# Two-layer trunk: gated recurrence, windowed attention and seven-product feed-forward layers

A Trainium2 kernel in Tile, and a series of changes to it. Each change is traced through the code, then its result is given.

The kernel runs a gated recurrent mixer and a windowed attention mixer over 1024 tokens, each followed by a layer norm, a feed-forward layer and a second layer norm. Most large products split each fp32 operand into a high and a low part, and `mm3` issues three matmuls for them. The down projection cuts activations (`gd`) and weights into two-by-two blocks: `Down.operands` forms seven factor pairs in the order `ORDER = [1, 2, 5, 6, 7, 3, 4]`, and `evacuate` adds the seven products into four quarters of `Y`. The weight combinations are computed earlier, while the recurrent heads are processed, by `slot_begin` and `lay`, which borrow rows of `Y` and store the sums in `bsd`. `Order` places instructions in program order, and the framework derives every semaphore wait from the tile accesses.

## The inputs

The reference program's inputs, by name, type and shape:

~~~text
x: float32 [1, 1024, 1024]
hgrn_w_in: float32 [1, 1024, 4096]
hgrn_lb_logits: float32 [2, 1024]
hgrn_gnorm_w: float32 [1, 128]
hgrn_w_out: float32 [1, 1024, 1024]
swa_w_q: float32 [1, 1024, 1024]
swa_sinks: float32 [1, 16]
swa_w_out: float32 [1, 1024, 1024]
shared_w_kv: float32 [1024, 512]
rel_bias: float32 [32, 16]
ffn_w_in: float32 [2, 1024, 5632]
ffn_conv_w: float32 [2, 3, 5632]
ffn_conv_b: float32 [2, 5632]
ffn_w_out: float32 [2, 2816, 1024]
ln_mix_g: float32 [2, 1024]
ln_mix_b: float32 [2, 1024]
ln_ffn_g: float32 [2, 1024]
ln_ffn_b: float32 [2, 1024]
~~~

## The kernel

This version passes the check below. Parts that the changes do not touch are left out, as marked.

~~~python
from contextlib import ExitStack, nullcontext
import numpy as np
import concourse.bass as bass
import concourse.tile as tile
from concourse import mybir
from concourse._compat import with_exitstack
from concourse.masks import make_identity
F32 = mybir.dt.float32
F32R = mybir.dt.float32r
U8 = mybir.dt.uint8
AF = mybir.ActivationFunctionType
ALU = mybir.AluOpType
P = 128
S = 1024
D = 1024
NB = S // P
KC = D // P
BL = 32
NH = 8
FF = 2816
NF = FF // P
ALPHA = float(4.0 ** 0.25)
LN_EPS = 1e-5
RMS_EPS = 1e-6
FAR = 3.0e38
BUCKETS = (list(range(16)) + [16] * 3 + [17] * 2 + [18] * 3 + [19] * 3 + [20] * 4 + [21] * 4
           + [22] * 5 + [23] * 6 + [24] * 6 + [25] * 7 + [26] * 8 + [27] * 10 + [28] * 10
           + [29] * 12 + [30] * 14 + [31] * 15)
def constant_arrays():
# ... lines 30 to 34 left out
    parts = [bs == bt, pair(1), pair(2) & (bs % 4 == 0), pair(2) & (bs % 4 == 1)] + [pair(1 << i) for i in range(2, 5)]
    for i, part in enumerate(parts):
        masks[:, i * BL:(i + 1) * BL] = part
    masks[:, 7 * BL:] = t > s
# ... lines 39 to 45 left out
class Order:
    def __init__(self):
        self.t = 0.0
        self.v = 0.0
        self.fill = None
        self.chains = []
    def vec(self, us, lag=0.2):
        self.v = max(self.v, self.t + lag) + us
    def behind(self, us, least):
        return max(self.v - self.t + us, least)
    def spawn(self, gen, delay=0.0):
        task = [self.t + delay, gen]
        self.chains.append(task)
        return task
    def step(self, task):
        try:
            wait = next(task[1])
# ... lines 63 to 66 left out
    def later(self, delay, make):
        def one():
            make()
            yield 0.0
        return self.spawn(one(), delay)
    def tick(self):
        for task in sorted(self.chains, key=lambda k: k[0]):
            if task[0] <= self.t:
                self.step(task)
        while self.fill and self.v < self.t + 1.5 and self.fill():
            pass
    def finish(self, tasks):
        for task in tasks:
            while task[1] is not None:
                self.step(task)
@with_exitstack
def trunk(ctx: ExitStack, tc: tile.TileContext, a: dict, out: bass.AP):
    nc = tc.nc
    PS = bass.MemoryType.PSUM
    od = Order()
    EN = mybir.EngineType
    cp = ctx.enter_context(tc.tile_pool(name="cp", bufs=1))
    sm = ctx.enter_context(tc.tile_pool(name="sm", bufs=2))
    sp = ctx.enter_context(tc.tile_pool(name="sp", bufs=1))
    mmp = ctx.enter_context(tc.tile_pool(name="mmp", bufs=4, space=PS))
    axp = ctx.enter_context(tc.tile_pool(name="axp", bufs=2, space=PS))
    drp = ctx.enter_context(tc.tile_pool(name="drp", bufs=1, space=bass.MemoryType.DRAM))
    ident = cp.tile([P, P], F32, name="ident")
    nhalf = cp.tile([P, 1], F32, name="nhalf")
    par = cp.tile([P, 17], F32, name="par")
    cwt = cp.tile([P, 2, 4, 2 * NF], F32, name="cwt")
    lbt = cp.tile([P, 2, NH], F32, name="lbt")
    msk = cp.tile([P, 7 * BL + P], U8, name="msk")
    edge = cp.tile([P, 120], F32, name="edge")
    T = cp.tile([P, 2, KC, S], F32R, name="T")
    Y = cp.tile([P, 8, D], F32, name="Y")
    HL = cp.tile([P, 12, 1024], F32R, name="HL")
    rim = sp.tile([P, 32], F32, name="rim")
    h2d = drp.tile([P, 8, D], F32, name="h2d")
    ynd = drp.tile([P, 8, D], F32, name="ynd")
    gd = drp.tile([P, NF, S], F32, name="gd")
    rbd = drp.tile([16, 2 * P], F32, name="rbd")
    gd1 = drp.tile([2, D], F32, name="gd1")
    nc.gpsimd.dma_start(gd1, a["ln_mix_g"])
    bsd = [drp.tile([P, FF // 256, 2, D], F32, name=f"bsd{l}") for l in range(2)]
    def psmm():
        return mmp.tile([P, 512], F32, name="psmm")
    def psax():
        return axp.tile([P, 1024], F32, name="psax")
    def urgent():
        return tc.high_priority(offset=300)
    ring = {"hl": 4, "raw": 0}
    tail = {}
    def raw_tail(pool):
        tail["raw"] = [pool.tile([P, 1024], F32, name=f"raw{i}") for i in range(3)]
    def hl_at(i):
        return HL[:, 2 * i:2 * i + 2, :]
    def load(loads):
        raw = tail["raw"][ring["raw"] % 3]
        ring["raw"] += 1
        for view, src in loads(raw):
            nc.sync.dma_start(view, src)
        return raw
    def low_part(lo, src, hi, eng):
        make = lambda e: e.tensor_tensor(lo, src, hi.bitcast(F32), op=ALU.subtract)
        if isinstance(eng, list):
# ... lines 133 to 135 left out
    def split_into(hl, raw, eng=None):
        nc.scalar.copy(hl[:, 0], raw)
        low_part(hl[:, 1], raw, hl[:, 0], eng)
        return hl
    def split_raw(raw, eng=None):
        ring["hl"] += 1
        return split_into(hl_at((ring["hl"] - 1) % 6), raw, eng)
    def unit(loads, eng=None):
        return split_raw(load(loads), eng)
    def col_unit(w, c0, eng=None):
        wv = w.rearrange("(kc p) c -> p kc c", p=P)
        hl = unit(lambda r: [(r.rearrange("p (k c) -> p k c", k=KC), wv[:, :, c0:c0 + P])], eng)
        return hl.rearrange("p h (k c) -> p h k c", k=KC)
    def mm3(ps, st, mv, start, stop, n=512):
        nc.tensor.matmul(ps, st(0), mv(0), start=start, stop=False)
        nc.tensor.matmul(ps, st(0), mv(1), start=False, stop=False)
        nc.tensor.matmul(ps, st(1), mv(0), start=False, stop=stop)
        od.t += 3 * n / 2365.0
    def mm32(ps, lhsT, rhs, start=True, stop=True, cost=0.218, **kw):
        nc.tensor.matmul(ps, lhsT, rhs, start=start, stop=stop, **kw)
        od.t += cost
    def tr(ps, src):
        nc.tensor.transpose(ps, src, ident)
        od.t += 0.109
    def proj_T(hl, half, ps):
        for kc in range(KC):
            mm3(ps, lambda i: hl[:, i, kc, :], lambda i: T[:, i, kc, half * 512:(half + 1) * 512],
                kc == 0, kc == KC - 1)
            od.tick()
    def proj_tok(us, tp, ps):
        for i in range(2):
            for kc in range(KC):
                mm3(ps[:, i * 256:(i + 1) * 256], lambda j: T[:, j, kc, (2 * tp + i) * P:(2 * tp + i + 1) * P],
                    lambda j: us[kc // 4][:, j, kc % 4, :], kc == 0, kc == KC - 1, n=256)
                od.tick()
    def split(hi, lo, src, eng=None):
        nc.scalar.copy(hi, src)
        return low_part(lo, src, hi, eng)
    def split_scaled(hi, lo, src, scale):
        nc.scalar.activation(hi, src, AF.Copy, scale=scale)
        nc.vector.scalar_tensor_tensor(lo, src, scale, hi.bitcast(F32), op0=ALU.mult, op1=ALU.subtract)
    half_stats = {}
    def ln_half(tb, i):
        if tb not in half_stats:
            half_stats[tb] = sm.tile([P, 2, 6], F32, name="st", bufs=8)
        nc.vector.bn_stats(half_stats[tb][:, i, :], Y[:, tb, i * 512:(i + 1) * 512])
    def ln_stats(tb):
        st = half_stats.pop(tb)
        mv = sm.tile([P, 2], F32, name="mv")
        rs = sm.tile([P, 1], F32, name="rs")
# ... lines 186 to 188 left out
        return mv, rs
    def ln_affine(tb, rows, dst, n=1):
        y = Y[:, tb, :]
        mv, rs = ln_stats(tb)
        parts = [slice(h * D // n, (h + 1) * D // n) for h in range(n)]
        for hs in parts:
            nc.vector.scalar_tensor_tensor(y[:, hs], y[:, hs], mv[:, 0:1], rows[0][:, hs],
                                           op0=ALU.subtract, op1=ALU.mult)
        for hs in parts:
            nc.vector.scalar_tensor_tensor(y[:, hs], y[:, hs], rs, rows[1][:, hs], op0=ALU.mult, op1=ALU.add)
            nc.sync.dma_start(dst(hs), y[:, hs])
    def turn_block(tb, spread):
# ... lines 201 to 204 left out
        split(T[:, 0, :, ts], T[:, 1, :, ts], ps.rearrange("p (k t) -> p k t", k=KC))
    def quarters(to, rows):
        for q in range(4):
            nc.sync.dma_start(to[q * 32:(q + 1) * 32].rearrange("p (b d) -> p b d", b=rows.shape[0] // 32),
                              rows[:, q * 256:(q + 1) * 256].rearrange("(b t) d -> t b d", t=32))
    def turn_squares(src, turned):
        nc.vector.transpose(turned.rearrange("p (k b t) -> p b k t", k=KC, b=4),
                            src.rearrange("p (b d k) -> p b k d", b=4, k=KC))
        od.vec(2.2)
    def split_turned(tb, turned):
        ts = slice(tb * P, (tb + 1) * P)
        split(T[:, 0, :, ts], T[:, 1, :, ts], turned.rearrange("p (k t) -> p k t", k=KC))
        od.vec(1.2)
# ... lines 218 to 227 left out
    def row_tiles(tiles, g, b):
        for r, v in zip(tiles, (g, b)):
            nc.sync.dma_start(r, bass.AP(tensor=v.tensor, offset=v.offset, ap=[[0, P], [1, D]]))
        return tiles
    def Y_to_T(h0, h1, t0, t1, eng=None):
        ts = slice(t0 * P, t1 * P)
        split(T[:, 0, h0:h1, ts], T[:, 1, h0:h1, ts], Y[:, h0:h1, ts], eng)
    def out_loads(rows, dh, kcs):
        return lambda r: [(r.rearrange("p (k c) -> p k c", c=512)[p0:p0 + n, i, :], src[:, dh * 512:(dh + 1) * 512])
                          for i, kc in enumerate(kcs) for p0, n, src in rows(kc)]
    def out_unit(rows, u, eng=None):
        hl = unit(out_loads(rows, 0, (2 * u, 2 * u + 1)), eng)
        return [hl[:, :, :512], hl[:, :, 512:]]
    def out_late(us, rows, u, TX):
        raw = load(out_loads(rows, 1, (2 * u, 2 * u + 1)))
        home = TX[:, u // 2].rearrange("p h k n -> p (h k n)")[:, u % 2 * 2048:(u % 2 + 1) * 2048]
        pair = home.rearrange("p (b h n) -> p h b n", b=2, h=2)
        split(pair[:, 0], pair[:, 1], raw.rearrange("p (b n) -> p b n", b=2))
        for b in range(2):
            us.append(home[:, b * 1024:(b + 1) * 1024].rearrange("p (h n) -> p h n", h=2))
    def out_part(ps, us, tb, kcs, first=0, last=KC - 1):
        for kc in kcs:
            mm3(ps, lambda j: T[:, j, kc, tb * P:(tb + 1) * P], lambda j: us[kc][:, j, :], kc == first, kc == last)
            od.tick()
    def out_proj(us, begun, rows, resid, ff, ln):
        tasks, late = [], []
        for tb in range(NB):
# ... lines 255 to 283 left out
    def piece(j):
        t = HL[:, j, :] if j < 12 else tail["R"][:, j - 12, :]
        return t.rearrange("p (h n) -> p h n", h=2)
    class Up:
        def __init__(self, l, pool, rx):
            self.l, self.rx = l, rx
            self.wv = a["ffn_w_in"][l].rearrange("(kc p) c -> p kc c", p=P)
            self.TX = pool.tile([P, 3, 2, 4, 512], F32R, name="TX")
            self.W, self.raw, self.pieces = {}, {}, 0
        def row_loads(self):
            l, b = self.l, a["ln_mix_b"]
            self.rows = HL[:, 7, :].bitcast(F32), self.rx[1]
            nc.sync.dma_start(self.rows[0], bass.AP(tensor=gd1.tensor, offset=gd1.offset + l * D, ap=[[0, P], [1, D]]))
            nc.sync.dma_start(self.rows[1], bass.AP(tensor=b.tensor, offset=b.offset + l * D, ap=[[0, P], [1, D]]))
# ... lines 298 to 329 left out
        def weights(self, fc):
            self.weight_load(fc)
            self.weight_sums(fc)
# ... lines 333 to 360 left out
        def product(self, p, fc, ps):
            TX = self.TX
# ... lines 363 to 407 left out
        def run(self, ready, down):
# ... lines 409 to 428 left out
            for fc in range(2, NF):
                if fc > 2:
                    self.weights(fc)
                for p in (1, 2, 6, 7, 4, 5, 3):
                    self.collect(p, fc, self.product(p, fc, banks[n % 8]))
                    n += 1
                    if fc == NF - 1 and p in (1, 6, 4):
                        down.ahead.append(down.operands(0, len(down.ahead)))
    class Down:
        H = NF // 2
        ORDER = [1, 2, 5, 6, 7, 3, 4]
        def __init__(self, l, raw):
            self.last = l == 1
            self.w, self.sums, self.tasks, self.ahead = a["ffn_w_out"][l], bsd[l], [], []
            self.raw = list(raw)
        def begin(self, pool, banks):
            self.banks = banks
            self.R = pool.tile([P, 2, self.H, 512], F32, name="R")
            n = len(self.ahead) % 3
            self.raw = self.raw[:3 - n] + [pool.tile([P, 1024], F32, name="rd")] + self.raw[3 - n:]
        def block_a(self, dst, k, ar, ac):
            nc.sync.dma_start(dst, gd[:, ac * self.H + k, ar * 512:(ar + 1) * 512])
        def block_b(self, dst, k, br, bc):
            f0 = (br * self.H + k) * P
            nc.sync.dma_start(dst, self.w[f0:f0 + P, bc * 512:(bc + 1) * 512])
        def sum_b(self, dst, k, t):
            i, j = {1: (0, 0), 3: (0, 1), 4: (1, 0), 2: (1, 1)}[t]
            nc.sync.dma_start(dst, self.sums[:, k, i, j * 512:(j + 1) * 512])
        def operands(self, i, k):
            p = self.ORDER[i]
            R = self.R[:, :, k, :] if i > 1 else None
            x = self.raw[0].rearrange("p (b n) -> p b n", b=2)
            self.raw = self.raw[1:] + self.raw[:1]
            if p == 1:
                self.block_a(x[:, 0], k, 0, 0)
                self.block_b(x[:, 1], k, 0, 0)
            elif p == 2:
                self.block_a(x[:, 0], k, 0, 1)
                self.block_b(x[:, 1], k, 1, 0)
            elif p == 5:
                self.block_a(R[:, 0], k, 1, 0)
                self.block_a(x[:, 0], k, 1, 1)
                self.sum_b(R[:, 1], k, 1)
                tt(R[:, 0], R[:, 0], x[:, 0], op=add)
                x = R
            elif p == 6:
                self.block_a(x[:, 0], k, 0, 0)
                self.sum_b(R[:, 1], k, 2)
                tt(R[:, 0], R[:, 0], x[:, 0], op=sub)
                x = R
            elif p == 7:
                self.block_a(x[:, 0], k, 1, 1)
                self.sum_b(x[:, 1], k, 3)
                tt(x[:, 0], x[:, 0], R[:, 0], op=sub)
            elif p == 3:
                self.block_a(x[:, 0], k, 0, 1)
                self.block_b(x[:, 1], k, 1, 1)
                tt(x[:, 0], x[:, 0], R[:, 0], op=sub)
            else:
                self.block_a(x[:, 0], k, 1, 1)
                self.sum_b(x[:, 1], k, 4)
            slots = {3: [10, 11, 12, 13, 14, 2, 7, 8, 9, 0, 1], 4: [6, 3, 4, 5, 2, 0, 1, 6, 3, 4, 5]}
            j = slots[p][k] if p in slots and not self.last else (i * self.H + k) % 15
            j = (j + 4) % 7 if j < 7 else j
            if j < 6:
                hl = hl_at(j)
            elif j == 6:
                hl = tail["R"][:, :2, :]
            else:
                hl = T[:, (j - 7) // 4, (j - 7) % 4 * 2:(j - 7) % 4 * 2 + 2, :]
            hl = hl.rearrange("p h (b n) -> p h b n", b=2)
            split(hl[:, 0], hl[:, 1], x)
            return hl
        def evacuate(self, p, tb, ps, ln):
            lo, hi = [Y[:, t, :].rearrange("p (h n) -> p h n", h=2) for t in (tb, tb + 4)]
            both = ps.unsqueeze(1).to_broadcast([P, 2, 512])
            if p == 1:
                for y in (lo, hi):
                    nc.vector.scalar_tensor_tensor(y, y, ALPHA, both, op0=ALU.mult, op1=ALU.add)
            elif p in (6, 7):
                tt(hi, hi, both, op=add)
            for y in {2: [lo[:, 0]], 5: [lo[:, 1], hi[:, 1]], 6: [lo[:, 1]], 3: [lo[:, 1]], 4: [hi[:, 0]]}.get(p, []):
                tt(y, y, ps, op=add)
            if p in (2, 3, 4, 7):
                ln_half(tb if p in (2, 3) else tb + 4, 0 if p in (2, 4) else 1)
            if p in (3, 4):
                task = ln(tb if p == 3 else tb + 4, self)
                if task is not None:
                    self.tasks.append(od.spawn(task))
        def product(self, i, ln):
            p, H = self.ORDER[i], self.H
            banks = self.banks[i % 2]
            hls, late = dict(enumerate(self.ahead)) if i == 0 else {}, H - (4 if p == 4 or self.last and p == 3 else 5)
            if self.last and p == 4:
                late = 0
            held = []
            steps = [(k, tb) for k in range(late) for tb in range(4)]
            for k, tb in steps + [(k, tb) for tb in range(4) for k in range(late, H)]:
                if k not in hls:
                    hls[k] = self.operands(i, k)
# ... lines 529 to 532 left out
                if k == H - 1:
                    if i < 2:
                        self.later.append(lambda p=p, tb=tb: self.evacuate(p, tb, banks[tb], ln))
                    elif p == 6 or self.last and p == 3:
                        held.append(tb)
                        if tb > 1:
                            self.evacuate(p, held.pop(0), banks[tb - 2], ln)
                    else:
                        self.evacuate(p, tb, banks[tb], ln)
# ... lines 542 to 557 left out
        def free_rows(self, j):
            return self.R[:, 0, 2 * j:2 * j + 2, :].rearrange("p a n -> p (a n)")
# ... lines 560 to 562 left out
    hgrn_pool = tc.tile_pool(name="hp", bufs=1, reuse_waits="tile")
    with tc.tile_pool(name="t", bufs=1, reuse_waits="tile") as raws, hgrn_pool as hp:
        raw_tail(raws)
        def ig_load(h, u):
            return load(lambda r: [(r.rearrange("p (k g c) -> p k g c", k=4, g=2)[:, :, g, :],
                                    w_iv[:, 4 * u:4 * u + 4, (2 + g) * D + h * P:(2 + g) * D + (h + 1) * P])
                                   for g in range(2)])
        def ig_split(raw, eng=None):
            return split_raw(raw, eng).rearrange("p h (k c) -> p h k c", k=4)
        def qf_load(h, g):
            c0 = g * D + h * P
            return load(lambda r: [(r.rearrange("p (k c) -> p k c", k=KC), w_iv[:, :, c0:c0 + P])])
        def qf_split(raw, eng=None):
            return split_raw(raw, eng).rearrange("p h (k c) -> p h k c", k=KC)
        VG = {-1: hp.tile([P, NB, 2, P], F32, name="VG", bufs=2)}
        values_in, soon, gated = [-1], [], {}
        def values(h, tb, ps):
# ... lines 580 to 586 left out
            if tb % 2:
                G = VG[h][:, tb - 1:tb + 1, 1, :]
                sg = hp.tile([P, 2, P], F32, name="sg")
# ... lines 590 to 602 left out
        def ig_block(h, us, tp, ahead=None):
            if tp == 0:
                VG[h] = hp.tile([P, NB, 2, P], F32, name="VG", bufs=2)
# ... lines 606 to 610 left out
            for tb in () if ahead else (2 * tp, 2 * tp + 1):
# ... lines 612 to 620 left out
                od.tick()
        def soon_all(left=0):
            while len(soon) > left:
                od.finish([soon.pop(0)])
# ... lines 625 to 655 left out
        one = hp.tile([P, P], F32, name="one")
        nc.gpsimd.memset(one, 1.0)
        A = hp.tile([P, NB, P], F32, name="A")
        nc.gpsimd.memset(A, 0.0)
        Ab = hp.tile([P, NB, BL], F32, name="Ab")
        nc.gpsimd.memset(Ab, 0.0)
        with tc.tile_pool(name="ep", bufs=1, reuse_waits="tile") as ep:
            pr = ep.tile([17, P], F32, name="pr")
            def x_load(tb):
                nc.sync.dma_start(Y[:, tb, :], x[tb * P:(tb + 1) * P, :])
# ... lines 666 to 673 left out
            def x_pair(tb):
                yield 0.0
                turn_block(tb, False)
                yield 0.5
                turn_block(tb + 1, False)
            warm = sm.tile([P, 1], F32, name="warm")
            mf = hp.tile([P, 7 * BL + P], F32, name="kd")
            nc.gpsimd.dma_start(pr[:16, :], a["hgrn_lb_logits"].rearrange("r (k p) -> (r k) p", p=P))
            nc.gpsimd.dma_start(pr[16:17, :], a["hgrn_gnorm_w"])
            with tc.manual_schedule(engines={EN.PE, EN.SP, EN.Activation, EN.DVE}):
# ... lines 684 to 690 left out
                lm = ep.tile([P, NH], F32, name="lm")
                le = ep.tile([P, 2, NH], F32, name="le")
# ... lines 693 to 741 left out
        def conv_params():
            yield 330.0
            for l in range(2):
                crs = []
                for k in range(2):
                    crs.append(hp.tile([88, P], F32, name="cr", bufs=2))
# ... lines 748 to 758 left out
            rb = hp.tile([32, 16], F32, name="rb")
            nc.scalar.dma_start(rb, a["rel_bias"])
            oh = hp.tile([32, 2 * P], F32, name="oh")
# ... lines 762 to 765 left out
            rl = hp.tile([16, 2 * P], F32, name="rl")
# ... lines 767 to 770 left out
        def qf(h, weights):
            qs = hp.tile([P, S], F32, name="qs")
            fg = hp.tile([P, S], F32, name="fg")
            kp = hp.tile([P, S], F32, name="kp", bufs=2)
            for half in range(2):
                ts = slice(half * 512, (half + 1) * 512)
                ps = psmm()
                proj_T(weights["f"], half, ps)
                nc.scalar.activation(fg[:, ts], ps, AF.Sigmoid)
                nc.scalar.activation(fg[:, ts], fg[:, ts], AF.Identity, bias=lbt[:, 0, h:h + 1],
                                     scale=lbt[:, 1, h:h + 1])
                nc.scalar.activation(kp[:, ts], fg[:, ts], AF.Identity, bias=one[:, 0:1], scale=-1.0)
                yield
                ps = psmm()
                proj_T(weights["q"], half, ps)
                nc.scalar.activation(qs[:, ts], ps, AF.Sigmoid)
                def query(ts=ts, ps=ps):
                    nc.vector.tensor_tensor(qs[:, ts], qs[:, ts], ps, op=ALU.mult)
                    od.vec(0.7)
                if half == 0:
                    soon.append(od.later(1.2, query))
                else:
                    query()
                yield
            weights["out"] = qs, fg, kp
        def recur(h, qs, fg, kp):
            qp = hp.tile([P, S], F32, name="qp")
            tot = hp.tile([P, S], F32, name="tot")
            def column_sums(ps, r, n):
                rv = r.rearrange("p (c b t) -> p c b t", b=P // BL, t=n)
                for b in range(P // BL):
                    mm32(ps[b * BL:(b + 1) * BL], one[:, :BL], rv[:, :, b, :], cost=ps.shape[1] / 2400.0,
                         tile_position=(0, b * BL))
            def place(dst, mi, src, view=lambda t: t):
                mask = view(msk[:, mi * BL:(mi + 1) * BL])
                nc.vector.copy_predicated(dst, mask.unsqueeze(1).to_broadcast(list(dst.shape)), src)
                od.vec(0.4)
            def second(v, m):
                return v.rearrange("p c (b u m) -> p c b u m", u=2, m=m)[:, :, :, 1, :]
            def scores(i, pv, K, Q):
# ... lines 811 to 823 left out
                return put
            def blocks(i, pv, K, Q):
                m = 1 << i
                for c in range(NB):
# ... lines 828 to 832 left out
                def put():
                    for b in range(P // (2 * m)):
                        o = 2 * m * b
                        nc.scalar.copy(A[o:o + m, :, o + m:o + 2 * m], pv[o:o + m, :, o + m:o + 2 * m])
                return put
            def stash(i, t):
                halves = lambda v: v.rearrange("p (b u m) -> p b u m", u=2, m=1 << i)
                nc.scalar.copy(halves(t)[:, :, 1, :], halves(qp)[:, :, 1, :])
                nc.scalar.copy(halves(t)[:, :, 0, :], halves(kp)[:, :, 0, :])
                return t
# ... lines 843 to 859 left out
            r0 = hp.tile([P, S], F32, name="St")
# ... lines 861 to 867 left out
            r2 = hp.tile([P, 2, S // 4, 2], F32, name="kd")
# ... lines 869 to 885 left out
            early = stash(4, hp.tile([P, S], F32, name="kd"))
# ... lines 887 to 900 left out
            early = stash(6, hp.tile([P, S], F32, name="kd"))
# ... lines 902 to 916 left out
            kd = hp.tile([P, S], F32, name="kd")
# ... lines 918 to 921 left out
            V, G = VG[h][:, :, 0, :], VG[h][:, :, 1, :]
# ... lines 923 to 926 left out
            St = hp.tile([P, NB, P], F32, name="St")
            for c in range(NB - 1):
# ... lines 929 to 931 left out
                else:
                    nc.vector.scalar_tensor_tensor(St[:, c + 1, :], St[:, c, :], tot[:, off + c:off + c + 1], pc,
                                                   op0=ALU.mult, op1=ALU.add)
            od.vec(2.4)
            yield od.behind(0.3, 2.6)
            ps = psax()
            for c in range(NB):
                cs = slice(c * P, (c + 1) * P)
                mm32(ps[:, cs], A[:, c, :], V[:, c, :], stop=c == 0)
                if c:
                    mm32(ps[:, cs], qp[:, cs], St[:, c, :], start=False)
            od.finish(gated[h])
            og = hp.tile([P, NB, P], F32, name="og")
            pv = ps.rearrange("p (c t) -> p c t", c=NB)
            nc.vector.tensor_tensor(og, pv, G, op=ALU.mult)
            od.vec(1.2)
            values_done[0] = h
            normed.append(od.spawn(norm(h, pv, og)))
        def norm(h, pv, og):
            ss = sm.tile([P, NB], F32, name="ss")
            junk = hp.tile([P, P], F32, name="sq")
            for c in range(NB):
                if c == NB // 2:
                    yield 2.4
                nc.scalar.activation(junk, pv[:, c, :], AF.Square, accum_out=ss[:, c:c + 1])
            nc.gpsimd.tensor_scalar(ss, ss, 1.0 / P, RMS_EPS, op0=ALU.mult, op1=ALU.add)
            nc.gpsimd.tensor_tensor(ss, ss, nhalf.to_broadcast([P, NB]), op=ALU.pow)
            yield 5.4
            nc.vector.tensor_tensor(og, og, ss.unsqueeze(2).to_broadcast([P, NB, P]), op=ALU.mult)
            od.vec(1.2)
            yield od.behind(1.2, 2.4 if h == NH - 1 else 3.4)
            ps = psax()
            for c in range(NB):
                tr(ps[:, c * P:(c + 1) * P], og[:, c, :])
            if h < NH - 1:
                nc.scalar.activation(Y[:, h, :], ps, AF.Copy, scale=par[:, 16:17])
            else:
                for t in range(0, NB, 2):
                    ts = slice(t * P, (t + 2) * P)
                    split_scaled(T[:, 0, h, ts], T[:, 1, h, ts], ps[:, ts], par[:, 16:17])
        pairs = FF // 256
        lead = [0, 3, 2, 2, 2, 2, 1, 0]
        begins = [4] + [8 * h + lead[h] for h in range(1, NH)]
        free, units, loaded, summed = {r: 0 for r in (0, 2, 4, 6)}, list(range(2 * pairs)), [], []
        slot_no = [-1]
        pending, lowparts, movelows, old = [], [], [], []
        def lay_low():
            lowparts.pop(0)[1]()
            od.vec(1.2)
        def lay_moved():
            movelows.pop(0)[2]()
            od.vec(1.2)
        def lay():
            if lowparts and lowparts[0][0] <= od.t:
                lay_low()
            elif pending:
                pending.pop(0)()
                od.vec(0.65, 0.0)
            elif movelows and movelows[0][1] <= od.t:
                lay_moved()
            else:
                return False
            return True
        def moves(tp):
            for h in (0, 4):
                while len(normed) < NH - 1 or normed[NH - 2][1] is not None:
                    yield 0.2
                lows = []
                Y_to_T(h, min(h + 4, NH - 1), 2 * tp, 2 * tp + 2, lows)
                movelows.append((tp, od.t + 1.4, lows[0]))
                yield 2.6
        def rest():
            while lowparts:
                lay_low()
            od.finish(old)
            soon[:] = [t for t in soon if t[1] is not None]
            old[:] = soon
        def slot_begin():
            slot_no[0] += 1
            n = slot_no[0]
            while summed and summed[0][2] < n:
                i, r, _ = summed.pop(0)
                nc.sync.dma_start(bsd[i // pairs][:, i % pairs, :, :], Y[:, r:r + 2, :])
                free[r] = n + 1
            rows = [r for r in free if free[r] <= n <= begins[r] + 1]
            if units and rows:
                i, r = units.pop(0), rows[0]
                for k in range(2):
                    row = (k * pairs + i % pairs) * P
                    nc.sync.dma_start(Y[:, r + k, :], a["ffn_w_out"][i // pairs][row:row + P, :])
                loaded.append((i, r, n))
                free[r] = 9 * NH
            while loaded and loaded[0][2] <= n - 2:
                i, r, _ = loaded.pop(0)
                blocks = Y[:, r:r + 2, :].rearrange("p a (b n) -> p a b n", b=2)
                (b11, b12), (b21, b22) = [(blocks[:, k, 0], blocks[:, k, 1]) for k in range(2)]
                for x, y, z in ((b11, b12, b11), (b12, b22, b12), (b22, b22, b11), (b21, b21, b22)):
                    pending.append(lambda x=x, y=y, z=z: tt(x, y, z, op=sub))
                last = pending.pop()
                pending.append(lambda i=i, r=r, last=last: (last(), summed.append((i, r, slot_no[0]))))
        def slot_end(wait, *makes):
            rest()
            lows = []
            for make in makes:
                make(lows)
            for i, low in enumerate(lows):
                lowparts.append((od.t + wait + 1.0 * i, low))
        values_done, normed = [-1], []
        wo = a["hgrn_w_out"][0]
        rows1 = lambda k: [(0, P, wo[k * P:(k + 1) * P, :])]
        out_us = []
        def out_split(raw, eng=None):
            hl = split_raw(raw, eng)
            out_us.extend([hl[:, :, :512], hl[:, :, 512:]])
        with tc.manual_schedule(engines={EN.PE, EN.SP, EN.Activation, EN.DVE, EN.Pool}):
            w = w0
            nw, nraw = {}, {g: qf_load(1, k) for k, g in ((1, "f"), (0, "q"))}
            make_w = [lambda to, g=g: nw.update({g: qf_split(nraw[g], to)}) for g in "fq"]
            steps = qf(0, w)
            od.fill = lay
            for k in range(4):
                slot_begin()
                next(steps)
                slot_end(2.0 if k % 2 else 3.4, *(make_w[k - 1:k] if k else ()))
            for _ in steps:
                pass
            ready = [(0, w["out"])]
            def all_heads():
                h = -1
                while h < NH - 1:
                    while not ready:
                        yield 0.2
                    h, args = ready.pop(0)
                    yield from recur(h, *args)
            task = od.spawn(all_heads())
            w = nw
            for h in range(1, NH):
                us, nw = [], {}
                raws = [ig_load(h, u) for u in range(2)]
                make_ig = [lambda to, u=u: us.append(ig_split(raws[u], to)) for u in range(2)]
                steps = qf(h, w)
                for k, make in enumerate(((), make_ig[:1], make_ig[1:], ())):
                    slot_begin()
                    next(steps)
                    slot_end(2.0 if k % 2 else 3.4, *make)
                for _ in steps:
                    pass
                if h < NH - 1:
                    nraw = {g: qf_load(h + 1, k) for k, g in ((1, "f"), (0, "q"))}
                    make_w = [lambda to, g=g: nw.update({g: qf_split(nraw[g], to)}) for g in "fq"]
                    make_w = [(), make_w[:1], make_w[1:], ()]
                else:
                    oraw = [load(out_loads(rows1, 0, (2 * u, 2 * u + 1))) for u in range(3)]
                    make_w = [lambda to, u=u: out_split(oraw[u], to) for u in range(4)]
                    make_w, moved = [make_w[:2], make_w[2:3], make_w[3:], ()], []
                for tp in range(NB // 2):
                    if tp == lead[h]:
                        ready.append((h, w["out"]))
                    slot_begin()
                    if h == NH - 1 and tp:
                        moved.append(od.spawn(moves(tp - 1), 0.8))
                        if tp == 1:
                            rest()
                            oraw.append(load(out_loads(rows1, 0, (6, 7))))
                    ig_block(h, us, tp)
                    slot_end(2.0, *make_w[tp])
                if ready:
                    raise ValueError("a head has not begun")
                w = nw
            if units or loaded or pending or summed:
                raise ValueError("a unit is left")
            while lowparts:
                lay_low()
            soon_all()
            od.finish([params] + moved[:2])
            moved.append(od.spawn(moves(NB // 2 - 1), 3.0))
            us = out_us
            begun = []
            def out_pass(ps, tb, x, w, kcs, start=False):
                for kc in kcs:
                    nc.tensor.matmul(ps, T[:, x, kc, tb * P:(tb + 1) * P], us[kc][:, w, :],
                                     start=start and kc == 0, stop=False)
                    od.t += 512 / 2365.0
                    od.tick()
# ... lines 1116 to 1119 left out
            for tb in range(4):
                out_pass(begun[tb], tb, 0, 1, [KC - 2])
                movelows.sort(key=lambda m: m[0])
                while movelows and movelows[0][0] <= tb // 2:
                    lay_moved()
                out_pass(begun[tb], tb, 1, 0, range(KC - 1))
            while values_done[0] < NH - 1:
                od.step(task)
            od.finish(moved)
            while movelows:
                lay_moved()
            od.fill = None
            ps = psax()
            for tb in range(4, 6):
                begun.append(ps[:, (tb - 4) * 512:(tb - 3) * 512])
                out_part(begun[tb], us, tb, range(KC - 1))
            od.finish(normed)
    def ffn(l, begun, us, rows, resid, end_rows, ln):
        with tc.tile_pool(name=f"t{l}", bufs=1, reuse_waits="tile") as pool:
            tail["R"] = pool.tile([P, 3, 1024], F32R, name="HT")
            tail["raw"] = [pool.tile([P, 1024], F32, name=f"rx{i}") for i in range(3)]
            down = Down(l, tail["raw"])
            with tc.tile_pool(name=f"u{l}", bufs=1, reuse_waits="tile") as pu:
                up = Up(l, pu, tail["raw"])
                lns = out_proj(us, begun, rows, resid, up, up.ln)
                up.run(lns, down)
            with tc.tile_pool(name=f"d{l}", bufs=1, reuse_waits="tile") as pd:
                down.begin(pd, up.pairs)
                return down.run(end_rows, ln)
    def ln_next(tb, down):
        ln_affine(tb, [down.free_rows(j) for j in range(2)], lambda hs: h2d[:, tb, hs])
        return ln_mid(tb)
    lns = ffn(0, begun, us, rows1, lambda tb: x[tb * P:(tb + 1) * P, :],
              (a["ln_ffn_g"][0], a["ln_ffn_b"][0]), ln_next)
    with (tc.tile_pool(name="ta", bufs=1, reuse_waits="tile") as raws,
          tc.tile_pool(name="at", bufs=1, reuse_waits="tile") as at):
        raw_tail(raws)
        Kh = at.tile([P, 2, 2, S], F32R, name="Kh")
        tri = at.tile([P, 2, P], F32, name="tri")
        nc.scalar.dma_start(tri, a["tri"])
        sinks = at.tile([P, P], F32, name="sk")
# ... lines 1161 to 1164 left out
        Kl = at.tile([P, 2, S], F32R, name="Kl")
        Vt = at.tile([P, NB, 256], F32, name="Vt")
# ... lines 1167 to 1187 left out
        def v_part(tp):
            ps = psmm()
            proj_tok(uv, tp, ps)
            nc.scalar.copy(Vt[:, 2 * tp:2 * tp + 2, :], ps.rearrange("p (a b) -> p a b", a=2))
        wq = a["swa_w_q"][0].rearrange("(p kc) (h e) -> p kc h e", p=P, e=64)
        W0 = at.tile([P, 2, 4, P], F32, name="W0")
        bfs = {}
        def bias_load(c):
            pp, r = divmod(c, 4)
            bfs[c] = at.tile([P, 2, P], F32, name="bf", bufs=3)
            nc.sync.dma_start(bfs[c], bass.AP(tensor=rbd.tensor, offset=rbd.offset + (8 * pp + r) * 2 * P,
                                              ap=[[1, P], [8 * P, 2], [1, P]]))
# ... lines 1200 to 1207 left out
        def q_proj(hl):
            qs, done = [], []
            yield qs, done
            for half in range(2):
                q = at.tile([P, 2, 512], F32R, name="q", bufs=3)
# ... lines 1213 to 1222 left out
        def q_part(q, ps, e):
            es, os = slice(64 * e, 64 * e + 64), slice(64 - 64 * e, 128 - 64 * e)
            nc.scalar.activation(q[es, e, :], ps[es], AF.Copy, scale=-0.125)
            return lambda: nc.vector.scalar_tensor_tensor(q[os, e, :], ps[es], -0.125, q[es, e, :].bitcast(F32),
                                                          op0=ALU.mult, op1=ALU.subtract)
        def q_split(q, ps):
            for low in [q_part(q, ps, e) for e in range(2)]:
                low()
        class Step:
            def __init__(self, c, bp, q):
                self.c, self.bp, self.q = c, bp, q
                self.pp, self.r = divmod(c, 4)
                self.ps = psax()
                self.pv = self.ps.rearrange("p (e j s) -> p e j s", e=2, j=2)
# ... lines 1237 to 1246 left out
            def take(self):
                Xs = at.tile([P, 2, 2, P + 32], F32, name="X", bufs=4)
                self.X, self.Xs = Xs[:, :, :, :P], Xs[:, :, :, :P + 1]
                nc.scalar.copy(self.X, self.pv[:, :, :, P:])
# ... lines 1251 to 1263 left out
            def exps(self):
                nm = sm.tile([P, 2, 2], F32, name="nm")
                self.dn = sm.tile([P, 2, 2], F32, name="dn")
# ... lines 1267 to 1271 left out
            def shares(self):
                nc.vector.reciprocal(self.dn, self.dn)
                nc.vector.tensor_tensor(self.X, self.X, self.dn.unsqueeze(3).to_broadcast([P, 2, 2, P]), op=ALU.mult)
            def turn(self):
                self.pt = psmm()
                for i in range(4):
                    tr(self.pt[:, i * P:(i + 1) * P], self.X[:, i // 2, i % 2, :])
            def keep(self):
                self.W = W0 if self.bp % 2 else Y[:, NB - 1, :].rearrange("p (k g s) -> p k g s", k=2, g=4)
                for k in range(2):
                    nc.vector.tensor_tensor(self.W[:, k], self.pt.rearrange("p (g s) -> p g s", g=4),
                                            tri[:, k, :].unsqueeze(1).to_broadcast([P, 4, P]), op=ALU.mult)
# ... lines 1284 to 1302 left out
        def rows2(k):
            pp, r = divmod(k, 4)
            return [(64 * e, 64, wo2[(8 * pp + 4 * e + r) * 64:(8 * pp + 4 * e + r + 1) * 64, :]) for e in range(2)]
# ... lines 1306 to 1313 left out
        def make_lows():
            while lows:
                lows.pop(0)()
        with tc.manual_schedule(engines={EN.PE, EN.Activation, EN.DVE, EN.Pool}):
# ... lines 1318 to 1345 left out
            nc.scalar.activation(sm.tile([P, 1], F32, name="warm"), nhalf, AF.Exp)
# ... lines 1347 to 1351 left out
            for c in range(8):
                fill = q_proj(hl) if c < 7 else last_filler()
                nq, nd = next(fill)
                for bp in range(0, 4, 2):
# ... lines 1356 to 1390 left out
                    if c == 7:
                        next(fill)
                        next(fill)
                        old[1].turn()
                    pair[1].exps()
                    if old:
                        old[1].keep()
                    for _ in range(4 if c < 7 else 2):
                        next(fill)
# ... lines 1400 to 1402 left out
                    nd.clear()
                    older, old = old, pair
                q = nq
            for _ in range(2):
                ps = psax()
                begun.extend([ps[:, :512], ps[:, 512:]])
            old[1].shares()
            finish_two(*older)
            old[0].turn()
            old[0].keep()
            out_part(begun[2], us, 2, range(2))
            old[1].turn()
            old[1].keep()
            Y_to_T(6, 7, 4, 8)
            out_part(begun[2], us, 2, range(2, 6))
            finish_two(*old)
            out_part(begun[2], us, 2, [6])
            out_part(begun[3], us, 3, range(7))
            for tb in range(4, 6):
                out_part(begun[tb], us, tb, range(7))
    def ln_end(tb, down):
        ln_affine(tb, [down.free_rows(j) for j in range(2)], lambda hs: out[0, tb * P:(tb + 1) * P, hs],
                  1 if tb < NB - 1 else 2)
    ffn(1, begun, us, rows2, lambda tb: h2d[:, tb, :], (a["ln_ffn_g"][1], a["ln_ffn_b"][1]), ln_end)
_INS = ["x", "hgrn_w_in", "hgrn_lb_logits", "hgrn_gnorm_w", "hgrn_w_out", "swa_w_q", "swa_sinks", "swa_w_out",
        "shared_w_kv", "rel_bias", "ffn_w_in", "ffn_conv_w", "ffn_conv_b", "ffn_w_out",
        "ln_mix_g", "ln_mix_b", "ln_ffn_g", "ln_ffn_b"]
def build(arrays):
    import concourse.bacc as bacc
    nc = bacc.Bacc("TRN2", target_bir_lowering=False, num_devices=1, dynamic_dma_scratch_size=1024)
    aps = {n: nc.dram_tensor(f"in_{n}_dram", v.shape, mybir.dt.from_np(v.dtype), kind="ExternalInput").ap()
           for n, v in arrays.items()}
    out = nc.dram_tensor("out_0_dram", (1, S, D), F32, kind="ExternalOutput").ap()
    with tile.TileContext(nc) as tc, tc.manual_schedule(engines={mybir.EngineType.PE}):
        trunk(tc, aps, out)
    return nc
# ... lines 1439 to 1446 left out
~~~

## The check

Each version is built for the chip and then run in the instruction-level simulator with its race detector on. The run must end, and the outputs must be finite and agree with the reference within bounds. A version can fail by a data race (a PSUM bank conflict among them), a semaphore race, a deadlock, NaN or inf, wrong values, a read of memory that it has not written, or a refusal by the build. The simulator fills memory that was never written with NaN and refuses most reads of bytes that still belong to an earlier tile. Tile gives a tile its slot at its first write; tiles of one tag take their slots in the order in which the code first writes them, while other ready work may be reordered; a deadlock over slots is found when the kernel is built.

## Change 1, to the kernel above

~~~diff
--- before.py
+++ after.py
@@ -474,12 +474,12 @@
             elif p == 6:
                 self.block_a(x[:, 0], k, 0, 0)
                 self.sum_b(R[:, 1], k, 2)
-                tt(R[:, 0], R[:, 0], x[:, 0], op=sub)
+                tt(R[:, 0], R[:, 0], x[:, 0], op=add)
                 x = R
             elif p == 7:
                 self.block_a(x[:, 0], k, 1, 1)
                 self.sum_b(x[:, 1], k, 3)
-                tt(x[:, 0], x[:, 0], R[:, 0], op=sub)
+                tt(x[:, 0], R[:, 0], x[:, 0], op=sub)
             elif p == 3:
                 self.block_a(x[:, 0], k, 0, 1)
                 self.block_b(x[:, 1], k, 1, 1)
~~~

In Down.operands, the p == 6 combination of R[:, 0] and x[:, 0] becomes an addition, and the p == 7 subtraction swaps its operands. Two things are to be checked: whether R[:, 0] after p == 6 is the left factor that evacuate's additions expect with sum_b's second sum, and whether x[:, 0] formed from that R[:, 0] at p == 7 and p == 3 is the factor each product requires.

`slot_begin` computes `(b11, b12, b11), (b12, b22, b12), (b22, b22, b11), (b21, b21, b22)` as differences. With A and B indexed by the arguments of `block_a` and `block_b`, sum 1 is B01 − B00, sum 3 is B11 − B01, sum 2 is B11 − B01 + B00, and sum 4 is B10 − sum 2. After p == 5, `R[:, 0]` is A10 + A11. `evacuate` adds products 1, 6, 7 and 4 into `hi[:, 0]`, which needs A10·B00 + A11·B10. Product 1 brings A00·B00, so product 6 must bring −A00·sum 2. The new line makes `R[:, 0]` equal A10 + A11 + A00, and the sign is wrong.

At p == 7 the swapped line gives R − A11 = A10 + A00, where A00 − A10 is required. `hi[:, 0]` therefore gains 2·A00·sum 2 + 2·A10·sum 3. At p == 3 the factor is A01 − A10 − A11 − A00, and `lo[:, 1]` ends at A00·(2·B00 − B01) + A01·B11 where A00·B01 + A01·B11 is due. Only `lo[:, 0]`, products 1 and 2, is right, so the normalised output is wrong.

Verdict: it gives wrong values.

Result: the version gave wrong values.

~~~text
output 0 (1, 1024, 1024): relative error 1.864e-01 (under 2e-2 is asked for); farthest at (0, 837, 368): -0.884882926940918 for 0.3104526698589325
~~~

## Change 2, to the kernel above

~~~diff
--- before.py
+++ after.py
@@ -469,7 +469,7 @@
                 self.block_a(R[:, 0], k, 1, 0)
                 self.block_a(x[:, 0], k, 1, 1)
                 self.sum_b(R[:, 1], k, 1)
-                tt(R[:, 0], R[:, 0], x[:, 0], op=add)
+                tt(R[:, 0], x[:, 0], R[:, 0], op=sub)
                 x = R
             elif p == 6:
                 self.block_a(x[:, 0], k, 0, 0)
~~~

In Down.operands at p == 5, R[:, 0] becomes x[:, 0] minus R[:, 0] where it was their sum. Two things are to be checked: whether the new R[:, 0], used at p == 5 and carried into p == 6, 7 and 3, still yields products that evacuate adds up to the right blocks, and whether the in-place subtract reads R[:, 0] and x[:, 0] only after both block_a transfers land.

Index A and B by the arguments of `block_a` and `block_b`, and call the p == 5 factor X. The later lines make it X − A00 at p == 6, A11 − X + A00 at p == 7 and A01 − X + A00 at p == 3. `slot_begin` stores sum 1 = B01 − B00, sum 2 = B11 − B01 + B00, sum 3 = B11 − B01 and sum 4 = B10 − sum 2.

Adding products 1, 5, 6 and 7 as `evacuate` does gives `hi[:, 1]` = X·B01 + A11·(B11 − B01). Products 1, 6, 7 and 4 give `hi[:, 0]` = X·B00 + A11·(B10 − B00). X must be A10 + A11. With X = A11 − A10 both quarters carry A10 negated: A11·B11 − A10·B01 and A11·B10 − A10·B00. In `lo[:, 1]` X multiplies sum 1 + sum 2 − B11, which is zero, so that quarter stays right.

The subtract reads tiles that both `block_a` transfers write, so the framework makes it wait for both completions. Its output matches its second input element for element, which is harmless. The upper 512 tokens come out wrong.

Verdict: it gives wrong values.

Result: the version gave wrong values.

~~~text
output 0 (1, 1024, 1024): relative error 7.676e-02 (under 2e-2 is asked for); farthest at (0, 837, 880): -0.8943473100662231 for -0.3302082121372223
~~~

## Change 3, to the kernel above

~~~diff
--- before.py
+++ after.py
@@ -483,7 +483,7 @@
             elif p == 3:
                 self.block_a(x[:, 0], k, 0, 1)
                 self.block_b(x[:, 1], k, 1, 1)
-                tt(x[:, 0], x[:, 0], R[:, 0], op=sub)
+                tt(x[:, 0], R[:, 0], x[:, 0], op=sub)
             else:
                 self.block_a(x[:, 0], k, 1, 1)
                 self.sum_b(x[:, 1], k, 4)
~~~

In Down.operands at p == 3, the subtraction that fills x[:, 0] swaps its operands, giving R[:, 0] minus the loaded block. Two things are to be checked: whether R[:, 0] still holds the p == 6 combination for the same k when p == 3 reads it, and whether the product of x[:, 0] with the block_b half has the sign with which evacuate adds it to lo[:, 1].

`self.R` is `[P, 2, self.H, 512]` with H = 11, so every k owns its plane. In `ORDER`, 6 precedes 7 and 3. In `operands` only the branches 5 and 6 write `R[:, 0]`; the p == 7 subtraction writes `x[:, 0]` in a raw buffer. At p == 3 the plane for k therefore still holds A10 + A11 − A00, with A and B indexed as in `block_a` and `block_b`. The first place holds.

`evacuate` builds `lo[:, 1]` from products 1, 5, 6 and 3, all added. `slot_begin` gives sum 1 = B01 − B00 and sum 2 = B11 − B01 + B00. Products 1, 5 and 6 add up to A00·(B01 − B11) + (A10 + A11)·B11. The target A00·B01 + A01·B11 then needs product 3 to be (A01 + A00 − A10 − A11)·B11.

The swapped line gives A10 + A11 − A00 − A01, the exact negative, while `3: [lo[:, 1]]` still goes through `op=add`. The quarter ends at A00·(B01 − 2·B11) + 2·(A10 + A11)·B11 − A01·B11: wrong values in the lower tokens' right-hand columns.

Verdict: it gives wrong values.

Result: the version gave wrong values.

~~~text
output 0 (1, 1024, 1024): relative error 1.076e-01 (under 2e-2 is asked for); farthest at (0, 410, 928): -2.131758451461792 for -1.1377414464950562
~~~

## Change 4, to the kernel above

~~~diff
--- before.py
+++ after.py
@@ -469,21 +469,21 @@
                 self.block_a(R[:, 0], k, 1, 0)
                 self.block_a(x[:, 0], k, 1, 1)
                 self.sum_b(R[:, 1], k, 1)
-                tt(R[:, 0], R[:, 0], x[:, 0], op=add)
+                tt(R[:, 0], x[:, 0], R[:, 0], op=sub)
                 x = R
             elif p == 6:
                 self.block_a(x[:, 0], k, 0, 0)
                 self.sum_b(R[:, 1], k, 2)
-                tt(R[:, 0], R[:, 0], x[:, 0], op=sub)
+                tt(R[:, 0], R[:, 0], x[:, 0], op=add)
                 x = R
             elif p == 7:
                 self.block_a(x[:, 0], k, 1, 1)
                 self.sum_b(x[:, 1], k, 3)
-                tt(x[:, 0], x[:, 0], R[:, 0], op=sub)
+                tt(x[:, 0], R[:, 0], x[:, 0], op=sub)
             elif p == 3:
                 self.block_a(x[:, 0], k, 0, 1)
                 self.block_b(x[:, 1], k, 1, 1)
-                tt(x[:, 0], x[:, 0], R[:, 0], op=sub)
+                tt(x[:, 0], R[:, 0], x[:, 0], op=sub)
             else:
                 self.block_a(x[:, 0], k, 1, 1)
                 self.sum_b(x[:, 1], k, 4)
@@ -984,9 +984,6 @@
         def lay():
             if lowparts and lowparts[0][0] <= od.t:
                 lay_low()
-            elif pending:
-                pending.pop(0)()
-                od.vec(0.65, 0.0)
             elif movelows and movelows[0][1] <= od.t:
                 lay_moved()
             else:
@@ -1006,29 +1003,22 @@
             od.finish(old)
             soon[:] = [t for t in soon if t[1] is not None]
             old[:] = soon
-        def slot_begin():
-            slot_no[0] += 1
-            n = slot_no[0]
-            while summed and summed[0][2] < n:
-                i, r, _ = summed.pop(0)
-                nc.sync.dma_start(bsd[i // pairs][:, i % pairs, :, :], Y[:, r:r + 2, :])
-                free[r] = n + 1
-            rows = [r for r in free if free[r] <= n <= begins[r] + 1]
-            if units and rows:
-                i, r = units.pop(0), rows[0]
-                for k in range(2):
-                    row = (k * pairs + i % pairs) * P
-                    nc.sync.dma_start(Y[:, r + k, :], a["ffn_w_out"][i // pairs][row:row + P, :])
-                loaded.append((i, r, n))
-                free[r] = 9 * NH
-            while loaded and loaded[0][2] <= n - 2:
-                i, r, _ = loaded.pop(0)
-                blocks = Y[:, r:r + 2, :].rearrange("p a (b n) -> p a b n", b=2)
-                (b11, b12), (b21, b22) = [(blocks[:, k, 0], blocks[:, k, 1]) for k in range(2)]
-                for x, y, z in ((b11, b12, b11), (b12, b22, b12), (b22, b22, b11), (b21, b21, b22)):
-                    pending.append(lambda x=x, y=y, z=z: tt(x, y, z, op=sub))
-                last = pending.pop()
-                pending.append(lambda i=i, r=r, last=last: (last(), summed.append((i, r, slot_no[0]))))
+        def down_sums():
+            n = FF // 256
+            for l in range(2):
+                wb = a["ffn_w_out"][l].rearrange("(r k p) (c n) -> r c p k n", r=2, k=n, c=2)
+                t1, t3, t4, t2 = [bsd[l][:, :, i, j * 512:(j + 1) * 512] for i in range(2) for j in range(2)]
+                steps = [((t1, wb[0, 0]), (t3, wb[1, 1]), (t2, wb[1, 1]), (t4, wb[1, 0])),
+                         ((t1, wb[0, 1]), (t3, wb[0, 1])), ((t2, t1),), ((t4, t2),)]
+                for i, step in enumerate(steps):
+                    for dst, src in step:
+                        for k0, k1 in ((0, 3), (3, 6), (6, 9), (9, n)):
+                            if i:
+                                nc.gpsimd.dma_start(dst[:, k0:k1], src[:, k0:k1], accum_op=add)
+                            else:
+                                nc.sync.dma_start(dst[:, k0:k1], src[:, k0:k1])
+                            yield 4.5
+                    yield 16.0
         def slot_end(wait, *makes):
             rest()
             lows = []
@@ -1050,7 +1040,6 @@
             steps = qf(0, w)
             od.fill = lay
             for k in range(4):
-                slot_begin()
                 next(steps)
                 slot_end(2.0 if k % 2 else 3.4, *(make_w[k - 1:k] if k else ()))
             for _ in steps:
@@ -1064,6 +1053,7 @@
                     h, args = ready.pop(0)
                     yield from recur(h, *args)
             task = od.spawn(all_heads())
+            sums = od.spawn(down_sums())
             w = nw
             for h in range(1, NH):
                 us, nw = [], {}
@@ -1071,7 +1061,6 @@
                 make_ig = [lambda to, u=u: us.append(ig_split(raws[u], to)) for u in range(2)]
                 steps = qf(h, w)
                 for k, make in enumerate(((), make_ig[:1], make_ig[1:], ())):
-                    slot_begin()
                     next(steps)
                     slot_end(2.0 if k % 2 else 3.4, *make)
                 for _ in steps:
@@ -1087,7 +1076,6 @@
                 for tp in range(NB // 2):
                     if tp == lead[h]:
                         ready.append((h, w["out"]))
-                    slot_begin()
                     if h == NH - 1 and tp:
                         moved.append(od.spawn(moves(tp - 1), 0.8))
                         if tp == 1:
@@ -1098,12 +1086,10 @@
                 if ready:
                     raise ValueError("a head has not begun")
                 w = nw
-            if units or loaded or pending or summed:
-                raise ValueError("a unit is left")
             while lowparts:
                 lay_low()
             soon_all()
-            od.finish([params] + moved[:2])
+            od.finish([params, sums] + moved[:2])
             moved.append(od.spawn(moves(NB // 2 - 1), 3.0))
             us = out_us
             begun = []
~~~

The weight sums in bsd now come from copying and accumulating DMAs in down_sums instead of vector subtractions in Y, and Down.operands changes four combinations to match. Two things are to be checked: whether the new sums and combinations give products that evacuate's unchanged additions turn into the right blocks, and whether each accumulating transfer in down_sums starts after the transfers that wrote its source and destination.

With B indexed as `wb` is, `down_sums` only copies and adds: t1 = B00 + B01, t3 = B11 + B01, t2 = B11 + t1 and t4 = B10 + t2. The factors become A11 − A10 at p == 5, A11 − A10 + A00 at p == 6, A00 − A10 at p == 7 and A11 − A10 + A00 − A01 at p == 3. `evacuate` still adds product 1 to all four quarters through `both`, and adds 5, 6 and 3 to `lo[:, 1]`. Their total is A00·(2·B00 + B01 + 2·B11) + 2·(A11 − A10)·(B00 + B01 + B11) − A01·B11. The quarter needs A00·B01 + A01·B11. Those terms cancel only when products 1, 5 and 3 are subtracted there, and `evacuate` brings every product into `Y` by an addition.

The accumulating transfers are issued by `nc.gpsimd`, the copies by `nc.sync`. The sums are tiles of `drp`, so the framework sees each overlap and holds an accumulate until the writers of its source and destination complete; `wb` is an unwritten input. `od.finish([params, sums] + moved[:2])` drains the generator before `ffn`. The sums are in order, but the outputs are wrong.

Verdict: it gives wrong values.

Result: the version gave wrong values.

~~~text
output 0 (1, 1024, 1024): relative error 2.852e-01 (under 2e-2 is asked for); farthest at (0, 333, 1001): 2.563624143600464 for 0.9629839062690735
~~~
